# A change to a kernel

A Trainium2 kernel in raw Bass. Each change is traced through the code before it is run; then its result is given, and at the end why.

## The inputs

From the reference program:

~~~python
D_MODEL = 1024
BATCH = 1
SEQ = 256
DEPTH = 2
GRID_W = 64
CTX_LEN = 256
N_MIXERS = 2
HEAD_DIM = 64
N_HEADS = D_MODEL // HEAD_DIM
A_KV_HEADS = 4
A_GROUPS = N_HEADS // A_KV_HEADS
A_WINDOW = 128
A_BLOCK = 128
A_INNER = N_HEADS * HEAD_DIM
A_KV_DIM = A_KV_HEADS * HEAD_DIM
A_IN_DIM = 2 * A_INNER + 2 * A_KV_DIM
B_KH_MAX = 8
B_KW = 16
B_QW = 16
B_REG_W = 2 * B_KW
B_INNER = N_HEADS * HEAD_DIM
B_IN_DIM = 4 * B_INNER
ROPE_BASE = 10000.0
LN_EPS = 1e-5
NEG_INF = -1e30
DEEPNORM_ALPHA = (2.0 * DEPTH) ** 0.25
DEEPNORM_BETA = (8.0 * DEPTH) ** -0.25
N_LAYERS_A = (DEPTH + 1) // 2
N_LAYERS_B = DEPTH // 2
DEPTH_2 = 1
D_MIX = D_MODEL
D_ATTN = D_MIX // 2
N_HEADS_2 = D_ATTN // HEAD_DIM
D_CONV = D_MIX - D_ATTN
D_IN = 3 * D_ATTN + 2 * D_CONV
CONV_WIDTH = 31
DILATED_BRANCHES = ((128, 1), (512, 4), (2048, 16))
ATTN_BLOCK = 128
N_GROUPS = 4
EXPERTS_PER_GROUP = 8
N_EXPERTS = N_GROUPS * EXPERTS_PER_GROUP
TOP_K_INNER = 2
D_EXPERT = D_MODEL // 2
MOE_BLOCK = 256
def setup_inputs(seed=0):
    out = dict(first_inputs(seed))
    for name, value in second_inputs(seed + 1).items():
        if name != "x":
            out[name + "_2"] = value
    return out
def setup_inputs(seed=0):
    import zlib
    import numpy as np
    out = dict(_drawn_inputs(seed))
    spreads = {}
    factors = {'b_ada': 8.0,
     'a_sink': 8.0,
     'b_rel_bias': 4.073,
     'b_mod_2': 5.274,
     'g_norm1_2': 8.0,
     'conv_b_2': 6.868,
     'conv_ln_g_2': 8.0,
     'conv_ln_b_2': 8.0,
     'g_norm2_2': 4.923,
     'b_router_group_2': 8.0,
     'b_router_expert_2': 8.0}
    for name, (base, spread) in spreads.items():
        noise = np.random.default_rng([zlib.crc32(name.encode()), seed]).standard_normal(out[name].shape)
        drawn = base * np.exp(spread * noise) if base else spread * noise
        out[name] = __import__('jax').numpy.asarray(drawn.astype(out[name].dtype))
    for name, factor in factors.items():
        out[name] = (out[name] * factor).astype(out[name].dtype)
    return out
~~~

## The kernel

This version passes the check below. Parts that the changes do not touch are left out, as marked.

~~~python
from contextlib import ExitStack
import numpy as np
import concourse.bass as bass
from concourse import mybir
F32 = mybir.dt.float32
I32 = mybir.dt.int32
ACT = mybir.ActivationFunctionType
ALU = mybir.AluOpType
AX = mybir.AxisListType
P = 128
D = 1024
KT = D // P
S = 256
C = 256
T = S + C
NH = 16
HD = 64
KVH = 4
GRID_W = 64
KW = 16
REL_W, REL_H = 2 * KW - 1, 15
PADW = 2 * GRID_W - 1
BROWS = 6
# ... lines 24 to 35 left out
def const_layout():
    at, n = {}, 0
    for name, w in (("ident", P), ("fold", 3), ("eps", 2), ("mean", P), ("before", P), ("dist", 2 * S),
                    ("mult", 2 * S), ("col", GRID_W), ("slot", CAP), ("desc", NE),
# ... lines 40 to 43 left out
def constants():
    at, n = const_layout()
    out = np.zeros((P, n), np.float32)
    def put(name, a):
        out[:, at[name][0]:at[name][1]] = np.asarray(a, np.float32).reshape(a.shape[0], -1)
# ... lines 49 to 61 left out
    sub = np.arange(P) % HD
# ... lines 63 to 73 left out
    put("col", np.where((kc >= first) & (kc < first + KW), 0.0, -BIG)[:, ::-1])
    put("slot", np.tile(np.arange(CAP), (P, 1)))
    put("desc", np.tile(NE - np.arange(NE), (P, 1)))
    put("fold", np.arange(P)[:, None] % 32 == np.arange(3)[None, :])
# ... lines 78 to 86 left out
def chunk_plan():
    plan = []
    for stage, src, l, columns in (
            ("ada0", "w_ada", 0, range(4)), ("a_in", "a_w_in", 0, range(3)),
            ("ada0", "w_ada", 0, (4, 5)),
            ("a_in", "a_w_in", 0, (3, 4)),
            ("ada1", "w_ada", 1, range(4)), ("a_out", "a_w_out", 0, range(2)), ("ada1", "w_ada", 1, (4, 5)),
            ("b_in", "b_w_in", 0, range(8)),
            ("mod_a", "w_mod_2", 0, range(4)), ("b_out", "b_w_out", 0, range(2)), ("mod_a", "w_mod_2", 0, (4, 5)),
            ("c_in", "w_in_2", 0, (4, 3, 0, 1, 2)),
            ("mod_b", "w_mod_2", 0, range(6, 12)), ("c_out", "w_out_2", 0, range(2))):
        plan += [(stage, src, l, c) for c in columns]
# ... lines 99 to 132 left out
AHEAD = 3
def halves(un, n):
    return sum(-(-len(u[3]) // 2) for u in un[:n])
def build(nc, IN, consts_dram, relpad, out):
    CA, CN = const_layout()
    with ExitStack() as ctx:
        def sb(name, shape, dt=F32):
            return ctx.enter_context(nc.sbuf_tensor(name, shape, dt))
# ... lines 141 to 145 left out
        H = sb("H", [P, KT, T])
        U = sb("U", [P, KT * T])
        Q = sb("Q", [P, KT * T])
        G = sb("G", [P, KT * T])
        K = sb("K", [P, KT * T])
        prob = sb("prob", [P, AHEAD, 2 * T])
        probT = sb("probT", [P, 2 * T])
# ... lines 153 to 156 left out
        mod = sb("mod", [P, 2, 24, 2])
# ... lines 158 to 164 left out
        ps = ctx.enter_context(nc.psum_tensor("ps", [P, 8, 512], F32))
# ... lines 166 to 173 left out
        ident, meanm, before = cs("ident"), cs("mean"), cs("before")
        eps_ln, eps_rms = cs("eps")[:, 0:1], cs("eps")[:, 1:2]
        xrows = Q[:, :].rearrange("p (t f) -> p t f", t=4)
        vrows = K[:, 0:2 * P].rearrange("p (t f) -> p t f", t=2)
        crows = K[0:CONV_W, 512:512 + HID]
        uT = U[:, :].rearrange("p (j t) -> p j t", j=KT)
# ... lines 180 to 182 left out
        kTa = K[:, 0:1024].rearrange("p (j t) -> p j t", j=2)
        kSa = K[:, 1024:2048].rearrange("p (j t) -> p j t", j=2)
        va = K[:, 2048:3072].rearrange("p (t f) -> p t f", t=4)
        qTb = Q[:, 0:2048].rearrange("p (j t) -> p j t", j=KT)
        gTb = Q[:, 2048:4096].rearrange("p (j t) -> p j t", j=KT)
        kTb = K[:, :].rearrange("p (j t) -> p j t", j=KT)
        vb = G[:, :].rearrange("p (t f) -> p t f", t=4)
        sq = Q[:, :].rearrange("p (j t) -> p j t", j=KT)
        rstd = prob[:, 0, 0:512]
        mixT = U[:, 0:2048].rearrange("p (j t) -> p j t", j=KT)
        h1T = U[:, 2048:4096].rearrange("p (j t) -> p j t", j=KT)
        qTc = K[:, 0:1024].rearrange("p (j t) -> p j t", j=4)
        kTc = K[:, 1024:2048].rearrange("p (j t) -> p j t", j=4)
        vcr = K[:, 2048:3072].rearrange("p (t f) -> p t f", t=2)
        sigb = K[:, 3072:4096].rearrange("p (j t) -> p j t", j=4)
        GLU_W = CONV_W - 1 + S
        glu = G[:, 0:4 * GLU_W].rearrange("p (j t) -> p j t", j=4)
        convo = G[:, 2048:3072].rearrange("p (j t) -> p j t", j=4)
        csq = G[:, 3072:4096].rearrange("p (j t) -> p j t", j=4)
        sq2 = Q[:, 0:2048].rearrange("p (j t) -> p j t", j=KT)
        h2T = Q[:, 2048:4096].rearrange("p (j t) -> p j t", j=KT)
        yacc = U[:, 0:2048]
        h2rows = U[:, 2048:4096].rearrange("p (t f) -> p t f", t=2)
        pick = flat[:, 0:2 * P].rearrange("p (t s) -> p t s", t=2)
        wpick = flat[:, 2 * P:4 * P].rearrange("p (t s) -> p t s", t=2)
        wpickT = flat[:, 4 * P:6 * P]
        xg = prob[:, 0, :].rearrange("p (j s) -> p j s", j=KT)
# ... lines 210 to 216 stand in the diff
        rbias = flat[:, 9 * P:9 * P + 36]
        keysel = H[:, 0, S:S + 2 * NE].rearrange("p (t e) -> p t e", t=2)
        wsel = H[:, 1, S:S + 2 * NE].rearrange("p (t e) -> p t e", t=2)
        ones = H[:, 2, S:S + P]
        table_in = sem("table_in")
        cst_in, vec_in, sink_in = sem("cst_in"), sem("vec_in"), sem("sink_in")
        x_in, taps_in, taps_ok = [sem("x_in"), sem("ctx_in")], sem("taps_in"), sem("taps_ok")
        rel_in, rel_out, rel_zero = sem("rel_in"), sem("rel_out"), sem("rel_zero")
        full = [sem(f"full{i}") for i in range(SLOTS)]
        pe_vec, vec_ok = sem("pe_vec"), sem("vec_ok")
        pe_x, x_ok = sem("pe_x"), sem("x_ok")
        sil_ok = sem("sil_ok")
        st = {n: sem(n + "_done") for n in ("ada0", "a_in", "a_out", "ada1", "b_in", "b_out", "mod_a", "c_in",
                                            "c_out", "mod_b")}
        tk = {(n, e): sem(f"{n}_taken_{e}") for n in ("a_in", "b_in", "c_in") for e in ("act", "dve")}
        tk.update({(n, "dve"): sem(f"{n}_taken_dve") for n in ("a_out", "b_out", "c_out")})
        mod_ok, u_ok = sem("mod_ok"), sem("u_ok")
# ... lines 234 to 236 left out
        for L in "abc":
            for n in ("scores", "max", "exp", "prob", "turned", "copied", "pv", "o"):
                at[L, n] = sem(f"{L}_{n}")
# ... lines 240 to 254 left out
        row_ok, col_done = sem("row_ok"), sem("col_done")
        CHUNKS = {"ada0": 0, "ada1": 6, "mod_a": 12, "mod_b": 18}
# ... lines 257 to 262 left out
        UN = {L: units(L) for L in "abc"}
# ... lines 264 to 269 left out
        for s in ("ada0", "ada1", "mod_a", "mod_b"):
# ... lines 271 to 275 left out
        def chunk(n, c):
            second, first = isinstance(n, int) and n == 1, isinstance(n, int) and n == 0
            if second and c < SLOTS // 2:
                return (K, G, Q)[c][:, :].rearrange("p (k n) -> p k n", k=KT), extra_in, 16 * SLOTS // 2
# ... lines 280 to 284 left out
        def _(sp):
            def load_bias(heads):
                sp.wait_ge(rel_out, 16)
                sp.wait_ge(at["a", "max"], len(UN["a"]))
                for h in heads:
                    if h >= 4:
                        sp.wait_ge(bias_used, 2 * (h // 2 - 1))
                    for half in range(2):
                        first = (h * REL_H + BROWS - 1 - half) * PADW
                        src = bass.AP(relpad.tensor, first, [[1, GRID_W], [PADW, BROWS], [1, GRID_W]])
                        sp.dma_start(bias[half * 64:half * 64 + 64, h % 4].rearrange("p (r c) -> p r c", r=BROWS),
                                     src).then_inc(bias_in[h % 4], 16)
            CF = CA["mean"][0]
            sp.dma_start(cst[:, 0:CF], consts_dram[:, 0:CF]).then_inc(cst_in, 16)
            for n, (stage, src, l, c) in enumerate(PLAN):
                if n - SLOTS == PLACE["b_in"][2]:
                    load_bias(range(4))
                if n - SLOTS == PLACE["mod_a"][0]:
# ... lines 303 to 306 left out
                w = IN[src][l, :, c * COLS:(c + 1) * COLS].rearrange("(k p) n -> p k n", p=P)
# ... lines 308 to 331 left out
            def stream(n, pair):
                load_pair(n, pair * 2, lambda c: sp.wait_ge((gate_done, up_done, down_done)[c // 2], n))
            load_pair(2, 4, lambda c: sp.wait_ge(*((up_done, 1), (down_done, 1), (down_done, 1),
                                                   (up_done, 2), (down_done, 2), (down_done, 2))[c]))
            with sp.Fori(3, PAIRS) as pair:
                stream(pair, pair)
            sp.wait_ge(peak_ok, 1)
            most = sp.value_load(peak[:, :], min_val=0, max_val=S)
            with ExitStack() as passes:
                for r in range(1, PASSES):
                    passes.enter_context(sp.If(most > CAP * r))
                    with sp.Fori(0, PAIRS) as pair:
                        stream(r * PAIRS + pair, pair)
# ... lines 345 to 348 left out
        def _(pool):
# ... lines 350 to 362 left out
            def mask_bias(p):
                for h in (2 * p, 2 * p + 1):
                    pool.wait_ge(bias_in[h % 4], 32 * (h // 4 + 1))
                    tile = bias[:, h % 4].rearrange("p (r c) -> p r c", r=BROWS)
                    pool.tensor_tensor(tile, tile, cs("col").unsqueeze(1).broadcast_to([P, BROWS, GRID_W]),
# ... lines 368 to 376 left out
        def _(pe):
            mm, tr = nc.tensor.matmul, nc.tensor.transpose
# ... lines 379 to 396 left out
                        pe.wait_ge(x_ok, i - 3)
                    for t in range(2):
                        last = tr(ps[:, 1 + j % 4, t * P:(t + 1) * P], xrows[:, 2 * half + t, j * P:(j + 1) * P], ident)
                    last.then_inc(pe_x, 1)
            def stream(stage, c, bank):
                n = PLACE[stage][c]
                landed(n)
                for i in range(2):
                    for t in range(4):
                        k = 2 * t + i
                        last = mm(ps[32 * t:32 * t + 32, bank, :], sil[:, k, :], slot(n)[:, k, :],
                                  start=(i == 0), stop=(i == 1))
# ... lines 409 to 417 stand in the diff
                for c in chunks:
                    stream(stage, c, banks[c % 2])
                    if c != chunks[0]:
                        fold(stage, c - 1, v0, nv, to)
                fold(stage, chunks[-1], v0, nv, to)
            pe.wait_ge(sil_ok, 1)
            stream("ada0", 0, 5)
            turn_rows(0)
            stream("ada0", 1, 6)
            fold("ada0", 0, 0, 2, 7)
            turn_rows(1)
            turn_taps()
            stream("ada0", 2, 5)
            fold("ada0", 1, 0, 2, 7)
            stream("ada0", 3, 6)
            fold("ada0", 2, 0, 2, 7)
            fold("ada0", 3, 0, 2, 7)
            def in_proj(stage, src, widths, after=None):
                jobs = JOBS[stage]
                seen = -1
                for i, (kind, m, c, col, _) in enumerate(jobs):
# ... lines 439 to 446 left out
                    for k in range(KT):
# ... lines 448 to 450 left out
                        if kind == "v":
                            t = m[1] if stage == "b_in" else m
                            wid = 256 if stage == "a_in" else 512
                            last = mm(ps[:, b, 0:wid], src[:, k, t * P:(t + 1) * P], w[:, col:col + wid],
                                      start=(k == 0), stop=(k == KT - 1))
                        else:
                            wid = widths[kind]
                            last = mm(ps[:, b, 0:wid], w[:, col:col + P], src[:, k, 0:wid],
# ... lines 459 to 468 left out
            def beside(i):
                rotate(i)
                if i == 13:
                    pe.wait_ge(rope_ok, 10)
                    modulation("ada0", (4, 5), 0, 2, (5, 6), 4)
            def rotate(i):
                if 1 <= i <= 10:
                    r = i - 1
                    if r == 0:
                        pe.wait_ge(table_in, 32)
                    pe.wait_ge(tk["a_in", "act"], r + 1)
                    if r >= 2:
                        pe.wait_ge(rope_ok, r - 1)
                    src = qT[:, r, 0:S] if r < 8 else kTa[:, r - 8, 0:S]
                    mm(ps[:, 4 + r % 2, 0:S], rotm, src, start=True, stop=True).then_inc(rot_done, 1)
# ... lines 484 to 490 stand in the diff
                    if n >= 2:
                        pe.wait_ge(at[L, "exp"], n - 1)
                    for x in range(2):
                        h = 2 * p + x
# ... lines 495 to 502 stand in the diff
                        for x in range(2):
                            last = tr(ps[:, 4 + i // 2, (i % 2) * S + x * P:(i % 2) * S + (x + 1) * P],
                                      prob[:, n % AHEAD, x * T + i * P:x * T + (i + 1) * P], ident)
# ... lines 506 to 511 stand in the diff
                        if i % 2 == 0:
                            pe.wait_ge(at[L, "copied"], halves(un, n) + i // 2 + 1)
                        for x in range(2):
                            last = mm(ps[x * HD:(x + 1) * HD, 6 + n % 2, 0:P], v_of(2 * p + x, kt),
                                      probT[:, i * S + x * P:i * S + (x + 1) * P],
                                      start=(i == 0), stop=(i == len(kts) - 1))
                    last.then_inc(at[L, "pv"], 1)
            def half(h):
                return slice((h % 2) * HD, (h % 2) * HD + HD)
            def q_a(h, kind, qb):
                c0 = (0 if kind == "lat" else S) + qb * P
                return qT[half(h), h // 2, c0:c0 + P]
            def k_a(h, kts):
                kv = h // (NH // KVH)
                src = kTa if kv % 2 == h % 2 else kSa
                return src[half(h), kv // 2, kts[0] * P:(kts[-1] + 1) * P]
            def v_a(h, kt):
                kv = h // (NH // KVH)
                return va[:, kt, kv * HD:(kv + 1) * HD]
            pe.wait_ge(rope_ok, 10)
# ... lines 532 to 538 stand in the diff
                    if m % 4 == 0:
                        landed(n)
                    if m >= 4 and ks[0] == 0:
                        pe.wait_ge(tk[stage, "dve"], m - 3)
                    for k in ks:
                        last = mm(ps[:, m % 4, 0:width], slot(n)[:, k, (m % 4) * P:(m % 4 + 1) * P], src[:, k, 0:width],
                                  start=(k == 0), stop=(k == KT - 1))
                    if k == KT - 1:
                        last.then_inc(st[stage], 1)
                if late < KT:
                    for m in range(4):
                        part(m, range(late))
                    pe.wait_ge(nm["lnc", "out"], 4)
                    for m in range(4):
                        part(m, range(late, KT))
                for m in range(4 if late < KT else 0, KT):
                    part(m, range(KT))
            def feature_sum(bank, mat, src, n, width, ready, done):
                for j in range(n):
                    pe.wait_ge(ready, j + 1)
                    last = mm(ps[:, bank, 0:width], mat, src[:, j, 0:width], start=(j == 0), stop=(j == n - 1))
                last.then_inc(done, 1)
            def norm_stats(N, src, width, before, gates):
                feature_sum(4, meanm, H, KT, width, before, nm[N, "mean"])
                stage, v0, nv = gates
                for c in (4, 5):
                    stream(stage, c, (3, 6)[c % 2])
                feature_sum(5, meanm, src, KT, width, nm[N, "sq"], nm[N, "var"])
# ... lines 567 to 573 stand in the diff
            norm_stats("lna", sq, T, tk["a_out", "dve"], ("ada1", 0, 2))
            in_proj("b_in", uT, {"q": S, "k": T, "g": S})
            pe.wait_ge(tk["b_in", "dve"], sum(j[4] == "dve" for j in JOBS["b_in"]))
            pe.wait_ge(tk["b_in", "act"], sum(j[4] == "act" for j in JOBS["b_in"]))
# ... lines 578 to 586 stand in the diff
            norm_stats("lnb", sq, S, tk["b_out", "dve"], ("mod_a", 2, 1))
            feature_sum(4, meanm, sq2, KT, S, nm["rms1", "sq"], nm["rms1", "var"])
            in_proj("c_in", h1T, {"a": S, "b": S, "q": S, "k": S})
# ... lines 590 to 605 stand in the diff
            fold("mod_b", 4, 2, 1, 6)
            fold("mod_b", 5, 2, 1, 6)
            pe.wait_ge(at["c", "o"], len(UN["c"]))
            pe.wait_ge(nm["lnc", "std"], 1)
            out_proj("c_out", mixT, S, late=4)
            feature_sum(4, meanm, sq2, KT, S, nm["rms2", "sq"], nm["rms2", "var"])
            pe.wait_ge(rt_in, 64)
            for t in range(2):
                for k in range(KT):
                    if t == 0:
                        pe.wait_ge(nm["rms2", "out"], k + 1)
                    last = mm(ps[:, 0, t * 64:t * 64 + 36], h2T[:, k, t * P:(t + 1) * P], wr[:, k, :],
# ... lines 618 to 627 left out
            mm(ps[:, 5, 0:NE], before, sel[:, 0, :], start=True, stop=True)
            mm(ps[:, 5, NE:2 * NE], ones, sel[:, 0, :], start=True, stop=False)
            mm(ps[:, 5, NE:2 * NE], before, sel[:, 1, :], start=False, stop=True)
            mm(ps[:, 5, 64:64 + NE], ones, sel[:, 0, :], start=True, stop=False)
            mm(ps[:, 5, 64:64 + NE], ones, sel[:, 1, :], start=False, stop=True).then_inc(ranks, 1)
            def gather(n):
                pe.wait_ge(pick_ok, n + 1)
                for j in range(KT):
                    for t in range(2):
                        last = mm(ps[:, j // 4, (j % 4) * P:(j % 4 + 1) * P], h2rows[:, t, j * P:(j + 1) * P],
# ... lines 638 to 640 left out
            def scatter(n):
                pe.wait_ge(wturn_ok, n + 1)
                for m in range(KT):
                    last = mm(ps[:, (7, 2, 3, 0)[m // 2], (m % 2) * S:(m % 2 + 1) * S], yrows[:, m * P:(m + 1) * P],
# ... lines 645 to 647 left out
            def experts(r, pair, first=False, final=False):
# ... lines 649 to 653 left out
                for i, done in enumerate((gate_done, up_done)):
                    for x in range(2):
                        pe.wait_ge(*chunk(n, 2 * i + x)[1:])
                    for k in range(KT):
                        for x in range(2):
                            last = mm(ps[x * CAP:(x + 1) * CAP, 2 + i, :], xg[:, k, x * CAP:(x + 1) * CAP],
# ... lines 660 to 682 left out
                for k in range(4):
                    for c in range(2):
                        for x in range(2):
                            last = mm(ps[x * CAP:(x + 1) * CAP, 5 + c, :], hidT[:, k, x * CAP:(x + 1) * CAP],
# ... lines 687 to 718 left out
        def _(act):
            a = nc.scalar.activation
            row = 0
            for name, n in VEC:
                src = IN[name]
                names = "a b" if len(src.shape) == 2 else "b"
                flat = src.rearrange("a b -> (a b)") if len(src.shape) == 2 else src
                r, t = row % P, row // P
                act.dma_start(vrows[r:r + n, t, :], flat.rearrange("(r f) -> r f", f=P)).then_inc(vec_in, 16)
                row += n
            act.dma_start(crows, IN["conv_w_2"][0]).then_inc(taps_in, 16)
            act.dma_start(sink[:, :], IN["a_sink"].broadcast_to([P, NH])).then_inc(sink_in, 16)
            act.wait_ge(cst_in, 16)
            act.wait_ge(vec_ok, 1)
            act.wait_ge(sil_zero, 1)
            a(sil[:, :, 0:3], vec[:, 0:3 * KT].rearrange("p (v k) -> p k v", v=3), ACT.Silu).then_inc(sil_ok, 1)
# ... lines 735 to 743 stand in the diff
                for i, (kind, m, _, _, eng) in enumerate(jobs):
                    if stage == "a_in" and i == 14:
                        mod_rows("ada0", (4, 5), (5, 6))
                    if eng == "act":
                        act.wait_ge(st[stage], i + 1)
                        how(kind, m, i % 4).then_inc(tk[stage, "act"], 1)
            def from_a(kind, m, b):
                if kind == "q":
                    return a(qT[:, m, :], ps[:, b, :], ACT.Copy, scale=HD ** -0.5)
                if kind == "k":
# ... lines 754 to 760 stand in the diff
                    act.wait_ge(at[L, "max"], n + 1)
                    if n >= AHEAD:
                        act.wait_ge(at[L, "turned"], n - AHEAD + 1)
                    s = soft[:, n % 4]
                    for x in range(2):
                        last = a(prob[:, n % AHEAD, x * T:x * T + w], ps[:, 2 * (n % 2) + x, 0:w], ACT.Exp,
                                 bias=s[:, 1, x:x + 1], accum_out=None if L == "c" else s[:, 2, x:x + 1])
                    for x in range(2 if L == "a" else 0):
                        h = 2 * un[n][0] + x
                        last = a(s[:, 3, x:x + 1], sink[:, h:h + 1], ACT.Exp, bias=s[:, 1, x:x + 1])
# ... lines 771 to 776 stand in the diff
                    if n >= 1:
                        act.wait_ge(at[L, "pv"], n)
                    for i in range(0, kts, 2):
                        w = min(2, kts - i) * S
# ... lines 781 to 788 stand in the diff
                    a(dst[:, j, 0:width], src[:, j, 0:width], ACT.Square).then_inc(nm[N, "sq"], 1)
            def root(N, bank, width, eps, scale=1.0):
                act.wait_ge(nm[N, "var"], 1)
                a(rstd[:, 0:width], ps[:, bank, 0:width], ACT.Sqrt, bias=eps, scale=scale).then_inc(nm[N, "std"], 1)
            def norm_stats(N, stage, width):
                squares(N, H, sq, KT, width, nm[N, "cent"])
                mod_rows(stage, (4, 5), (3, 6))
                root(N, 5, width, eps_ln)
            norm_stats("lna", "ada1", T)
            for j in range(KT):
                act.wait_ge(scaled, j + 1)
                a(uT[:, j, 0:S], H[:, j, 0:S], ACT.Identity, scale=mod[:, 1, 8 + j, 0:1], bias=mod[:, 1, j, 0:1])
                a(uT[:, j, S:T], H[:, j, S:T], ACT.Identity, scale=mod[:, 1, 8 + j, 1:2], bias=mod[:, 1, j, 1:2]
                  ).then_inc(u_ok, 1)
            def from_b(kind, m, b):
                if kind == "q":
                    return a(qTb[:, m, :], ps[:, b, 0:S], ACT.Copy, scale=HD ** -0.5)
                if kind == "k":
                    return a(kTb[:, m, :], ps[:, b, :], ACT.Copy)
                if kind == "v":
# ... lines 809 to 822 stand in the diff
            def rms_out(N, base, dst, gain_of, shift_of):
                for j in range(KT):
                    act.wait_ge(scaled, base + j + 1)
                    if shift_of:
                        ins = a(dst[:, j, 0:S], dst[:, j, 0:S], ACT.Identity, scale=gain_of(j), bias=shift_of(j))
                    else:
                        ins = a(dst[:, j, 0:S], dst[:, j, 0:S], ACT.Copy, scale=gain_of(j))
                    ins.then_inc(nm[N, "out"], 1)
            rms_out("rms1", KT, h1T, lambda j: gain[:, 0, j:j + 1], lambda j: mod2[:, j:j + 1])
            def from_c(kind, m, b):
                if kind == "b":
                    return a(sigb[:, m, :], ps[:, b, 0:S], ACT.Sigmoid)
                if kind == "q":
                    return a(qTc[:, m, :], ps[:, b, 0:S], ACT.Copy, scale=HD ** -0.5)
                if kind == "k":
# ... lines 838 to 845 stand in the diff
            root("lnc", 2, S, eps_rms, scale=float(D // HID))
            mod_rows("mod_b", (5,), (3, 5))
            for j in range(4):
                act.wait_ge(acc2_ok, j + 1)
                a(mixT[:, 4 + j, :], convo[:, j, :], ACT.Silu, scale=vc("conv_ln_g_2", j),
                  bias=vc("conv_ln_b_2", j)).then_inc(nm["lnc", "out"], 1)
            squares("rms2", H, sq2, KT, S, tk["c_out", "dve"])
            root("rms2", 4, S, eps_rms)
            rms_out("rms2", 2 * KT, h2T, lambda j: gain[:, 1, j:j + 1], lambda j: mod2[:, 24 + j:25 + j])
            def take_rows(b):
                act.wait_ge(h2r_turn, b + 1)
                dst = h2rows[:, b // 2, :].rearrange("q (j p) -> q j p", j=KT)[:, :, (b % 2) * 64:(b % 2 + 1) * 64]
                a(dst, ps[:, 1 + b, :].rearrange("q (p j) -> q j p", j=KT), ACT.Copy).then_inc(h2r_ok, 1)
# ... lines 859 to 866 left out
            def take_gather(n):
                act.wait_ge(gath, n * 2 + 1)
                a(xg[:, 0:4, :], ps[:, 0, :], ACT.Copy).then_inc(xg_act, 1)
            def experts(r, pair, final=False):
# ... lines 871 to 876 left out
                a(hidT[:, :, :], ps[:, 4, :], ACT.Copy).then_inc(hidT_ok, 1)
                act.wait_ge(wturn, n + 1)
                a(wpickT, ps[:, 4, 0:2 * P], ACT.Copy).then_inc(wturn_ok, 1)
                act.wait_ge(down_done, n + 1)
                a(yrows[:, 0:512], ps[:, 5, :], ACT.Copy).then_inc(yr_act, 1)
# ... lines 882 to 896 left out
            for b in range(0, 4, 2):
                act.wait_ge(oturn, b + 1)
                a(outrows[:, b // 2, 0:512], ps[:, b, :], ACT.Copy).then_inc(orow_ok, 1)
        @block.vector
        def _(dve):
# ... lines 902 to 924 left out
            def take_modulation(l):
                stage = f"ada{l}"
                dve.wait_ge(col_done, CHUNKS[stage] + 4)
                if l == 0:
                    dve.wait_ge(vec_ok, 1)
                step(take_columns(l, 0, 16))
                settle()
                v.tensor_scalar(mod[:, l, 8:16, :], mod[:, l, 8:16, :], 1.0, None, ALU.add).then_inc(mod_ok, 1)
                dve.wait_ge(mod_ok, 2 * l + 1)
            def take_gates(l):
                dve.wait_ge(col_done, CHUNKS[f"ada{l}"] + 6)
                step(take_columns(l, 16, 24))
# ... lines 937 to 945 stand in the diff
                    step(v.tensor_scalar(uT[:, j, 0:S], H[:, j, 0:S], mod[:, l, 8 + j, 0:1], mod[:, l, j, 0:1],
                                         ALU.mult, ALU.add))
                    v.tensor_scalar(uT[:, j, S:T], H[:, j, S:T], mod[:, l, 8 + j, 1:2], mod[:, l, j, 1:2],
                                    ALU.mult, ALU.add).then_inc(u_ok, 1)
            take_modulation(0)
            dve.wait_ge(x_ok, 2 * KT)
            modulate(0)
            tmp = probT[:, 0:512].rearrange("p (a t) -> p a t", a=2)
            dve.wait_ge(table_in, 32)
            dve.wait_ge(rel_out, 16)
            def rope(r):
# ... lines 957 to 975 left out
            def attention(L, prepare):
                un = UN[L]
                def row_max(n):
                    p, kind, qb, kts = un[n]
                    dve.wait_ge(at[L, "scores"], n + 1)
# ... lines 981 to 983 left out
                    if L == "a":
                        step(v.tensor_reduce(s[:, 0, :], sc, AX.X, ALU.max, negate=True))
                        settle()
                        v.tensor_tensor(s[:, 1, :], s[:, 0, :], negsink[:, 2 * p:2 * p + 2], ALU.min
                                        ).then_inc(at[L, "max"], 1)
                    else:
                        v.tensor_reduce(s[:, 1, :], sc, AX.X, ALU.max, negate=True).then_inc(at[L, "max"], 1)
                def sums(n):
                    w = len(un[n][3]) * P
                    s = soft[:, n % 4]
                    dve.wait_ge(at[L, "exp"], n + 1)
                    if L == "a":
                        step(v.tensor_tensor(s[:, 2, :], s[:, 2, :], s[:, 3, :], ALU.add))
                        settle()
                    if L == "c":
                        qb = un[n][2]
                        mult = cs("mult")[:, qb * S:qb * S + w]
                        for x in range(2):
                            pr = prob[:, n % AHEAD, x * T:x * T + w]
# ... lines 1003 to 1007 left out
                    for x in range(2):
                        pr = prob[:, n % AHEAD, x * T:x * T + w]
                        last = v.tensor_scalar(pr, pr, s[:, 4, x:x + 1], None, ALU.mult)
                    last.then_inc(at[L, "prob"], 1)
                def take_out(n):
                    p, kind, qb, _ = un[n]
                    dve.wait_ge(at[L, "pv"], n + 1)
                    src = ps[:, 6 + n % 2, 0:P]
                    c0 = (0 if kind == "lat" else S) + qb * P
                    if L == "a":
                        o = v.tensor_tensor(oT[:, p, c0:c0 + P], src, gT[:, p, c0:c0 + P], ALU.mult)
                    elif L == "b":
                        o = v.tensor_tensor(oT[:, p, c0:c0 + P], src, gTb[:, p, c0:c0 + P], ALU.mult)
                    else:
                        o = v.tensor_copy(mixT[:, p, c0:c0 + P], src)
                    o.then_inc(at[L, "o"], 1)
# ... lines 1024 to 1063 left out
            attention("a", mask_a)
            def residual(stage, l, parts):
                dve.wait_ge(mod_ok, 2 * l + 2)
                for m in range(KT):
# ... lines 1068 to 1070 left out
                    for i, (c0, c1) in enumerate(parts):
                        ins = v.scalar_tensor_tensor(H[:, m, c0:c1], ps[:, m % 4, c0:c1], mod[:, l, 16 + m, i:i + 1],
                                                     H[:, m, c0:c1], ALU.mult, ALU.add)
# ... lines 1074 to 1086 left out
            def scale_all(dst, src, w):
                for j in range(KT):
                    v.tensor_tensor(dst[:, j, 0:w], src[:, j, 0:w], rstd[:, 0:w], ALU.mult).then_inc(scaled, 1)
            take_modulation(1)
            part = probT[:, 0:16].rearrange("p (j c) -> p j c", c=2)
            g0, b0 = (vec[:, VAT[x]:VAT[x] + KT] for x in ("ln_g", "ln_b"))
            step(v.tensor_tensor(part, mod[:, 1, 8:16, :], b0.unsqueeze(2).broadcast_to([P, KT, 2]), ALU.mult))
            settle()
            step(v.tensor_tensor(mod[:, 1, 0:8, :], mod[:, 1, 0:8, :], part, ALU.add))
            step(v.tensor_tensor(mod[:, 1, 8:16, :], mod[:, 1, 8:16, :], g0.unsqueeze(2).broadcast_to([P, KT, 2]),
                                 ALU.mult))
            settle()
            residual("a_out", 0, ((0, S), (S, T)))
            center("lna", T)
            dve.wait_ge(nm["lna", "sq"], KT)
            scale_all(H, H, T)
# ... lines 1103 to 1108 left out
            jobs = JOBS["b_in"]
            for i, (kind, m, _, _, eng) in enumerate(jobs):
                if eng == "dve":
                    dve.wait_ge(st["b_in"], i + 1)
                    dst = kTb[:, m, :] if kind == "k" else vb[:, m[1], m[0] * 512:(m[0] + 1) * 512]
                    v.tensor_copy(dst, ps[:, i % 4, :]).then_inc(tk["b_in", "dve"], 1)
            attention("b", bias_b)
            def take_mod2(chunk, col, m0, m1, bank):
                dve.wait_ge(col_done, chunk)
                return v.tensor_tensor(mod2[:, m0:m1], ps[:, bank, col:col + m1 - m0],
                                       vec[:, VAT["b_mod_2"] + m0:VAT["b_mod_2"] + m1], ALU.add).then_inc(mod_ok, 1)
            def gains(i, name, col):
# ... lines 1121 to 1127 stand in the diff
            center("lnb", S)
            dve.wait_ge(nm["lnb", "sq"], KT)
            for j in range(KT + 1):
                if j < KT:
                    step(v.tensor_tensor(H[:, j, 0:S], H[:, j, 0:S], rstd[:, 0:S], ALU.mult))
                if j >= 1:
                    dve.wait_ge(dve_step, steps[0] - (j < KT))
                    i = j - 1
                    v.tensor_scalar(H[:, i, 0:S], H[:, i, 0:S], vc("ln_g", 8 + i), vc("ln_b", 8 + i),
                                    ALU.mult, ALU.add).then_inc(nm["lnb", "out"], 1)
            take_mod2(CHUNKS["mod_a"] + 6, 16, 16, 24, 7)
            dve.wait_ge(nm["lnb", "out"], KT)
# ... lines 1140 to 1146 left out
                                ).then_inc(tk["c_in", "dve"], 1)
            dve.wait_ge(tk["c_in", "dve"], 4)
            base = steps[0]
            for j in range(4):
                step(v.tensor_scalar(convo[:, j, :], glu[:, j, 0:S], conv_taps[:, j, 0:1], vc("conv_b_2", j),
                                     ALU.mult, ALU.add))
            for k in range(1, CONV_W):
                for j in range(4):
                    dve.wait_ge(dve_step, base + 4 * (k - 1) + j + 1)
                    ins = v.scalar_tensor_tensor(convo[:, j, :], glu[:, j, k:k + S], conv_taps[:, j, k:k + 1],
                                                 convo[:, j, :], ALU.mult, ALU.add)
                    if k < CONV_W - 1:
# ... lines 1159 to 1166 stand in the diff
            dve.wait_ge(conv_ok, 4)
            for j in range(4):
                v.tensor_tensor(convo[:, j, :], convo[:, j, :], probT[:, 0:S], ALU.subtract
                                ).then_inc(nm["lnc", "cent"], 1)
            dve.wait_ge(nm["lnc", "std"], 1)
            step(v.reciprocal(rstd[:, 0:S], rstd[:, 0:S]))
# ... lines 1173 to 1180 stand in the diff
                v.scalar_tensor_tensor(H[:, m, 0:S], ps[:, m % 4, 0:S], mod2[:, 16 + m:17 + m], H[:, m, 0:S],
                                       ALU.mult, ALU.add).then_inc(tk["c_out", "dve"], 1)
            dve.wait_ge(tk["c_out", "dve"], KT)
            invert("rms2", S)
            scale_all(h2T, H, S)
            def rr(i):
                return route[:, i, :].rearrange("p (t e) -> p t e", t=2)
            def r8(i):
                return route[:, i, 0:8].rearrange("p (t g) -> p t g", t=2)
            def r2(i, a=0):
                return route[:, i, a:a + 2]
            def bc(x, n):
# ... lines 1193 to 1311 left out
def kernel(**inputs):
# ... lines 1313 to 1318 left out
    for name in _INS:
        a = _np.ascontiguousarray(inputs[name])
        arrays[f"in_{name}"] = a
        aps[name] = nc.dram_tensor(f"in_{name}", a.shape, _mybir.dt.from_np(a.dtype), kind="ExternalInput").ap()
    arrays["in_consts"] = constants()
    consts = nc.dram_tensor("in_consts", arrays["in_consts"].shape, _mybir.dt.float32, kind="ExternalInput").ap()
    relpad = nc.dram_tensor("relpad", (NH * REL_H, PADW), _mybir.dt.float32, kind="Internal").ap()
# ... lines 1326 to 1329 left out
~~~

## The check

Each version is built for the chip and then run in the instruction-level simulator with its race detector on. The run must end, and the outputs must be finite and agree with the reference within bounds. A version can fail by a data race, a semaphore race, a deadlock, NaN or inf, wrong values, a read of memory that it has not written, or a refusal by the build. The simulator fills memory that was never written with NaN and refuses most reads of bytes that still belong to an earlier tile.

## Change 1, to the kernel above

~~~diff
--- before.py
+++ after.py
@@ -210,7 +210,15 @@
         yrows = probT[:, :]
         hidT = prob[:, 1, 0:512].rearrange("p (k s) -> p k s", k=4)
         sgl, hid = prob[:, 2, 0:512], prob[:, 2, 512:1024]
-        modrow = prob[:, 1, :].rearrange("p (b n) -> p b n", b=2)
+        EARLY = {"ada1": 2, "mod_a": 2, "mod_b": 3}
+        rows_after = prob[:, 1, :].rearrange("p (b n) -> p b n", b=2)
+        rows_beside = {"ada1": K[:, 3072:4096].rearrange("p (b n) -> p b n", b=2),
+                       "mod_a": U[:, :].rearrange("p (b i t) -> p b i t", b=4, i=2)[:, 0:2, :, S:T],
+                       "mod_b": U[:, 2048:3584].rearrange("p (b n) -> p b n", b=3)}
+        def modrow(stage, c):
+            if c < EARLY.get(stage, 0):
+                return rows_beside[stage][:, c]
+            return rows_after[:, c % 2, :]
         route = probT[:, :].rearrange("p (r n) -> p r n", n=2 * 32)
         outrows = Q[:, 0:2048].rearrange("p (t f) -> p t f", t=2)
         wr = flat[:, 6 * P:6 * P + KT * 36].rearrange("p (j n) -> p j n", j=KT)
@@ -409,9 +417,11 @@
                 last.then_inc(st[stage], 1)
             def fold(stage, c, v0, nv, bank):
                 pe.wait_ge(row_ok, CHUNKS[stage] + c + 1)
+                row = modrow(stage, c)
                 for m in range(4):
-                    col = (4 * c + m) * nv
-                    last = mm(ps[:, bank, col:col + nv], modrow[:, c % 2, m * P:(m + 1) * P],
+                    col = (S if stage != "ada0" and c < 4 else 0) + (4 * c + m) * nv
+                    part = row[:, m // 2, (m % 2) * P:(m % 2 + 1) * P] if len(row.shape) == 3 else row[:, m * P:(m + 1) * P]
+                    last = mm(ps[:, bank, col:col + nv], part,
                               cs("fold")[:, v0:v0 + nv], start=True, stop=True)
                 last.then_inc(col_done, 1)
             def modulation(stage, chunks, v0, nv, banks, to):
@@ -484,7 +494,7 @@
             pe.wait_ge(taps_ok, 1)
             in_proj("a_in", uT, {"q": T, "k": T, "g": T}, beside)
             pe.wait_ge(mod_ok, 2)
-            def attention(L, q_of, k_of, v_of):
+            def attention(L, q_of, k_of, v_of, stage, v0, nv):
                 un = UN[L]
                 def scores(n):
                     p, kind, qb, kts = un[n]
@@ -495,8 +505,11 @@
                         last = mm(ps[:, 2 * (n % 2) + x, 0:len(kts) * P], q_of(h, kind, qb), k_of(h, kts),
                                   start=True, stop=True)
                     last.then_inc(at[L, "scores"], 1)
-                for n in range(AHEAD):
+                for n in range(2):
                     scores(n)
+                for c in range(EARLY[stage]):
+                    stream(stage, c, (6, 7, 5)[c])
+                scores(2)
                 for n, (p, kind, qb, kts) in enumerate(un):
                     pe.wait_ge(at[L, "prob"], n + 1)
                     for i in range(len(kts)):
@@ -506,6 +519,9 @@
                     last.then_inc(at[L, "turned"], 1)
                     if n + AHEAD < len(un):
                         scores(n + AHEAD)
+                    if n == 0:
+                        for c in range(EARLY[stage]):
+                            fold(stage, c, v0, nv, 6)
                     if n >= 2:
                         pe.wait_ge(at[L, "o"], n - 1)
                     for i, kt in enumerate(kts):
@@ -532,7 +548,7 @@
             pe.wait_ge(swap_ok, 2)
             pe.wait_ge(tk["a_in", "dve"], 4)
             pe.wait_ge(tk["a_in", "act"], 18)
-            attention("a", q_a, k_a, v_a)
+            attention("a", q_a, k_a, v_a, "ada1", 0, 2)
             def out_proj(stage, src, width, late=KT):
                 def part(m, ks):
                     n = PLACE[stage][m // 4]
@@ -567,7 +583,7 @@
                 for c in (4, 5):
                     fold(stage, c, v0, nv, 7)
             pe.wait_ge(at["a", "o"], len(UN["a"]) - 1)
-            modulation("ada1", range(4), 0, 2, (4, 5), 6)
+            modulation("ada1", range(2, 4), 0, 2, (4, 5), 6)
             pe.wait_ge(at["a", "o"], len(UN["a"]))
             out_proj("a_out", oT, T)
             pe.wait_ge(mod_ok, 3)
@@ -578,9 +594,9 @@
             pe.wait_ge(mod_ok, 4)
             attention("b", lambda h, kind, qb: qTb[half(h), h // 2, qb * P:(qb + 1) * P],
                       lambda h, kts: kTb[half(h), h // 2, 0:len(kts) * P],
-                      lambda h, kt: vb[:, kt, h * HD:(h + 1) * HD])
+                      lambda h, kt: vb[:, kt, h * HD:(h + 1) * HD], "mod_a", 2, 1)
             pe.wait_ge(at["b", "o"], len(UN["b"]) - 1)
-            modulation("mod_a", range(4), 2, 1, (4, 5), 6)
+            modulation("mod_a", range(2, 4), 2, 1, (4, 5), 6)
             pe.wait_ge(at["b", "o"], len(UN["b"]))
             out_proj("b_out", oT, S)
             pe.wait_ge(mod_ok, 5)
@@ -590,16 +606,15 @@
             pe.wait_ge(tk["c_in", "act"], sum(j[4] == "act" for j in JOBS["c_in"]))
             pe.wait_ge(tk["c_in", "dve"], 4)
             pe.wait_ge(mod_ok, 6)
-            modulation("mod_b", range(3), 2, 1, (5, 6), 7)
-            pe.wait_ge(mod_ok, 7)
             attention("c", lambda h, kind, qb: qTc[half(h), h // 2, qb * P:(qb + 1) * P],
                       lambda h, kts: kTc[half(h), h // 2, 0:len(kts) * P],
-                      lambda h, kt: vcr[:, kt, h * HD:(h + 1) * HD])
+                      lambda h, kt: vcr[:, kt, h * HD:(h + 1) * HD], "mod_b", 2, 1)
             pe.wait_ge(at["c", "o"], len(UN["c"]) - 1)
             stream("mod_b", 3, 5)
             pe.wait_ge(conv_ok, 4)
             feature_sum(4, meanm, convo, 4, S, conv_ok, nm["lnc", "mean"])
             stream("mod_b", 4, 3)
+            pe.wait_ge(mod_ok, 7)
             fold("mod_b", 3, 2, 1, 6)
             feature_sum(2, meanm, csq, 4, S, nm["lnc", "sq"], nm["lnc", "var"])
             stream("mod_b", 5, 5)
@@ -735,9 +750,13 @@
             def mod_rows(stage, chunks, banks):
                 for c in chunks:
                     act.wait_ge(st[stage], c + 1)
-                    if c >= 2:
+                    if c >= 2 + EARLY.get(stage, 0):
                         act.wait_ge(col_done, CHUNKS[stage] + c - 1)
-                    a(modrow[:, c % 2, :], ps[:, banks[c % 2], :], ACT.Copy).then_inc(row_ok, 1)
+                    row = modrow(stage, c)
+                    src = ps[:, banks[c % len(banks)], :]
+                    if len(row.shape) == 3:
+                        src = src.rearrange("p (i t) -> p i t", i=2)
+                    a(row, src, ACT.Copy).then_inc(row_ok, 1)
             mod_rows("ada0", range(4), (5, 6))
             def evac_in(stage, how):
                 jobs = JOBS[stage]
@@ -754,7 +773,7 @@
                     return a(kTa[:, m, :], ps[:, b, :], ACT.Copy)
                 return a(gT[:, m, :], ps[:, b, :], ACT.Silu)
             evac_in("a_in", from_a)
-            def attention(L):
+            def attention(L, stage):
                 un = UN[L]
                 def exps(n):
                     w = len(un[n][3]) * P
@@ -771,6 +790,7 @@
                     last.then_inc(at[L, "exp"], 1)
                 exps(0)
                 exps(1)
+                mod_rows(stage, range(EARLY[stage]), (6, 7, 5))
                 for n in range(len(un)):
                     kts = len(un[n][3])
                     act.wait_ge(at[L, "turned"], n + 1)
@@ -781,8 +801,8 @@
                         a(probT[:, i * S:i * S + w], ps[:, 4 + i // 2, 0:w], ACT.Copy).then_inc(at[L, "copied"], 1)
                     if n + 2 < len(un):
                         exps(n + 2)
-            attention("a")
-            mod_rows("ada1", range(4), (4, 5))
+            attention("a", "ada1")
+            mod_rows("ada1", range(2, 4), (4, 5))
             def squares(N, src, dst, n, width, ready, base=0):
                 for j in range(n):
                     act.wait_ge(ready, base + j + 1)
@@ -809,14 +829,14 @@
                     return a(vb[:, m[1], m[0] * 512:(m[0] + 1) * 512], ps[:, b, :], ACT.Copy)
                 return a(gTb[:, m, :], ps[:, b, 0:S], ACT.Silu)
             evac_in("b_in", from_b)
-            attention("b")
+            attention("b", "mod_a")
             act.dma_start(wr[:, :, 0:NG], IN["w_router_group_2"][0].rearrange("(k p) n -> p k n", p=P)
                           ).then_inc(rt_in, 16)
             act.dma_start(wr[:, :, NG:NG + NE], IN["w_router_expert_2"][0].rearrange("(k p) n -> p k n", p=P)
                           ).then_inc(rt_in, 16)
             act.dma_start(rbias[:, 0:NG], IN["b_router_group_2"].broadcast_to([P, NG])).then_inc(rt_in, 16)
             act.dma_start(rbias[:, NG:NG + NE], IN["b_router_expert_2"].broadcast_to([P, NE])).then_inc(rt_in, 16)
-            mod_rows("mod_a", range(4), (4, 5))
+            mod_rows("mod_a", range(2, 4), (4, 5))
             norm_stats("lnb", "mod_a", S)
             squares("rms1", H, sq2, KT, S, nm["lnb", "out"])
             root("rms1", 4, S, eps_rms)
@@ -838,8 +858,7 @@
                     return a(kTc[:, m, :], ps[:, b, 0:S], ACT.Copy)
                 return a(vcr[:, m, :], ps[:, b, :], ACT.Copy)
             evac_in("c_in", from_c)
-            mod_rows("mod_b", range(3), (5, 6))
-            attention("c")
+            attention("c", "mod_b")
             mod_rows("mod_b", (3,), (3, 5))
             squares("lnc", convo, csq, 4, S, nm["lnc", "cent"])
             mod_rows("mod_b", (4,), (3, 5))
@@ -937,9 +956,9 @@
                 settle()
                 v.tensor_scalar(mod[:, l, 16:24, :], mod[:, l, 16:24, :], 1.0 / ALPHA, None, ALU.mult).then_inc(mod_ok, 1)
             def take_columns(l, c0, c1):
-                bank = (7, 4)[c0 > 0] if l == 0 else (6, 7)[c0 > 0]
+                bank, off = ((7, 4)[c0 > 0], 0) if l == 0 else ((6, 7)[c0 > 0], S if c0 == 0 else 0)
                 b = vec[:, VAT["b_ada"] + 24 * l + c0:VAT["b_ada"] + 24 * l + c1]
-                return v.tensor_tensor(mod[:, l, c0:c1], ps[:, bank, 2 * c0:2 * c1].rearrange("p (m c) -> p m c", c=2),
+                return v.tensor_tensor(mod[:, l, c0:c1], ps[:, bank, off + 2 * c0:off + 2 * c1].rearrange("p (m c) -> p m c", c=2),
                                        b.unsqueeze(2).broadcast_to([P, c1 - c0, 2]), ALU.add)
             def modulate(l):
                 for j in range(KT):
@@ -1121,7 +1140,7 @@
                 step(v.scalar_tensor_tensor(gain[:, i, :], mod2[:, col:col + KT], 1.0,
                                             vec[:, VAT[name]:VAT[name] + KT], ALU.add, ALU.mult))
                 settle()
-            take_mod2(CHUNKS["mod_a"] + 4, 0, 0, 16, 6)
+            take_mod2(CHUNKS["mod_a"] + 4, S, 0, 16, 6)
             dve.wait_ge(mod_ok, 5)
             gains(0, "g_norm1_2", 8)
             residual("b_out", 1, ((0, S),))
@@ -1159,8 +1178,8 @@
                         step(ins)
                     else:
                         ins.then_inc(conv_ok, 1)
-            take_mod2(CHUNKS["mod_b"] + 3, 0, 24, 36, 7)
             attention("c", bias_c)
+            take_mod2(CHUNKS["mod_b"] + 3, S, 24, 36, 6)
             dve.wait_ge(nm["lnc", "mean"], 1)
             step(v.tensor_scalar(probT[:, 0:S], ps[:, 4, 0:S], float(D // HID), None, ALU.mult))
             settle()
@@ -1173,8 +1192,9 @@
             settle()
             for j in range(4):
                 v.tensor_tensor(convo[:, j, :], convo[:, j, :], rstd[:, 0:S], ALU.mult).then_inc(acc2_ok, 1)
-            take_mod2(CHUNKS["mod_b"] + 6, 12, 36, 48, 6)
-            dve.wait_ge(mod_ok, 8)
+            take_mod2(CHUNKS["mod_b"] + 4, S + 12, 36, 40, 6)
+            take_mod2(CHUNKS["mod_b"] + 6, 16, 40, 48, 6)
+            dve.wait_ge(mod_ok, 9)
             gains(1, "g_norm2_2", 32)
             for m in range(KT):
                 dve.wait_ge(st["c_out"], m + 1)
~~~

### Trace

1. Inventory, in the diff's order.
- `modrow` becomes a function. The rows of `ada1` c=0,1 go to K[:,3072:4096], those of `mod_a` c=0,1 to the S:T halves of U, those of `mod_b` c=0..2 to U[:,2048:3584], and the rest to prob[:,1].
- `fold` puts chunks c<4 (not `ada0`) at column S+(4c+m)*nv and splits a 3-D row.
- PE `attention` streams the early chunks to banks 6, 7, 5 after scores(1). It folds them into bank 6 at n=0, before PV.
- Three `modulation` calls shrink or vanish, and the wait on `mod_ok` 7 moves.
- ACT `mod_rows` gets a new threshold, `c % len(banks)` and a rearrange. It is called inside `attention` after exps(1).
- DVE `take_columns` and `take_mod2` get S offsets. The `mod_b` take moves after attention c, and the last take splits in two, with `mod_ok` 9.

2. Shapes. K's tail gives [P,2,512], and `[:, c]` is 2-D. U has 4096 columns, so b=4, i=2, t=512. The slice 0:2, :, S:T then `[:, c]` is [P,2,256], and the PSUM source is rearranged to the same shape. Fold part m=3 is row[:,1,128:256], correct. U[:,2048:3584] is 3 x 512. PE reads SBUF and ACT writes it, so the operands are legal.

3. Do the new rows overwrite live data? For a, `kTa`, `kSa` and `va` end at 3072, so the tail of K is free among the printed views. For b, `uT` is dead after `b_in`: ACT writes only after exps(1), which needs scores issued behind in_proj. The definition of `oT` is left out; if it is U in the layout of `uT`, b writes only columns below S. For c, the rows cover `h1T`, whose last reader `c_in` precedes scores(0), while `mixT` ends at 2048. These close on the printed lines.

4. First trips of attention. PE issues scores(0) to banks 0,1 and scores(1) to 2,3, then streams to 6,7 (and 5 for c). Scores(2) waits for `exp` 1. ACT runs exps(0), exps(1) and then `mod_rows`, needing `st` 1, 2 (3), which PE gives without waiting on ACT. At n=0 PE transposes into bank 4 (and 5 for wider units), and scores(3) waits for `exp` 2. ACT reaches exps(2) after `turned` 1 and the copies, and its max needs scores(2). The folds wait for `row_ok`, already on its way. There is no cycle.

5. Bank use at n=0. Fold c=0 writes bank 6 after row_ok CHUNKS+1, when ACT has finished reading 6 and may be reading 7. Fold c=1 waits for the next row, so PV(1) in bank 7 comes after that read. For c, units hold at most two key tiles (`w` fits the S-wide `mult`), so only bank 4 is turned, and bank 5 is free for chunk 2.
PV uses bank 6 columns 0:128 and the folds use 256 and up. A later start=True clears written bits over the bank but keeps its data, as the Trainium skill's page "PSUM — Partial Sum Buffer" states. The folds are complete single matmuls, so their values survive.

6. Weight loads. PLAN indices: ada1 11..14, b_in 19..26, mod_a 27..30, mod_b 40..45. `c < SLOTS // 2` indexing three buffers suggests SLOTS is 6. The first `load_bias` comes before n=27 and waits for `rel_out` and for attention a. The second comes before n=33, after mod_a 0 and 1 are loaded. Waiting for `bias_used` there blocks nothing attention b needs. The lines of the slot waits are left out.

7. Do the row buffers in prob[:,1] hold? ada1 c=2,3 take slots 0,1. c=4 meets c>=4 and waits for col_done CHUNKS+3, fold 2 done. For mod_b, c=3 takes slot 1, c=4 slot 0, and c=5 waits for CHUNKS+4, fold 3 done. This is right. PE's in-order stream 2 or 3 puts `st` after the last transposes of prob.

8. Columns. ada1: 256..287, and the DVE reads off+0:off+32, matching. Gates: fold c=4 at 32 in bank 7, read at 2*16. mod_a: 256..271, matching. mod_b: c=0..2 at 256..267; c=3 at 268..271, read at S+12; c=4,5 at 16..23, read at 16. `mod_ok` counts 7, 8, 9 fit the wait for 9.

9. First mod_b take: `take_mod2(CHUNKS["mod_b"] + 3, S, 24, 36, 6)` after attention c. Meanwhile PE writes banks 5, 4 and 3, then `pe.wait_ge(mod_ok, 7)` precedes `fold("mod_b", 3, 2, 1, 6)`. That read is ordered against the fold.

10. Second take: `take_mod2(CHUNKS["mod_b"] + 4, S + 12, 36, 40, 6)`. Is it ordered against folds 4 and 5, which also write bank 6? CHUNKS is 18, so DVE waits for col_done 22, given by fold 3. PE then does feature_sum in bank 2, stream 5 in bank 5, and `fold("mod_b", 4, 2, 1, 6)`, waiting only for row_ok 23. Row 4 is copied by ACT before `root("lnc", ...)`.
DVE gets to its read after `std`, the reciprocal and four multiplies. During this PE runs stream 5, fold 4 and, after ACT copies row 5, fold 5. Neither fold waits for `mod_ok` 8, `acc2_ok` or anything else behind the DVE read, and the read does not wait for col_done 23 or 24. So a VectorE read of bank 6, all partitions, and TensorE writes to bank 6 are unordered.

11. Do disjoint columns (268..271 against 16..23) save it? The same PSUM page says two engines in one bank and quadrant collide even at different addresses, and asks for a guard by bank. The removed single take waited for CHUNKS+6, after both folds. Values would be right if no collision struck, since the bytes do not overlap.

12. Rest: the third take waits for 24, all folds done. The a and b `take` calls wait for four folds, and PE waits for mod_ok 3 or 5 before bank 6 is streamed again by chunk 5. Both are ordered.

13. Weighing: the early rows, folds and counts hold on the printed lines. The one fault is step 10, the DVE read of bank 6 after col_done 22 against folds 4 and 5. It should be reported as a PSUM bank conflict; the remaining doubt is whether the detector sees it at disjoint columns. The forecast is a data race.

Verdict before the run: it fails with a data race (chance of passing: 24 in 100).

### Result

The version failed with a data race.

~~~text
PsumBankConflict: PSUM bank conflict (core 0): DVE READ(ps) and the earlier PE WRITE(ps) both use PSUM bank 6, partitions 0-31, and nothing orders them: the earlier instruction is PE instruction #1884 and engine DVE is only synchronized with PE instructions through #1872.
Prior Instruction I-2831 :  PE Matmult out=[dt.float32@ps_set+3091:[[4096, 128], [1, 1]]] in=[dt.float32@cst_set+130:[[1573, 128], [1, 1]], dt.float32@prob_set+1408:[[3072, 128], [1, 128]]] start_tensor_calc=True stop_tensor_calc=True tile_size=(128, 128) tile_position=(0, 0)  update:S[col_done]++1
Current Instruction I-6784 : DVE TensorTensor wait:S[col_done]>=22 out=[dt.float32@mod2_set+36:[[48, 128], [1, 4]]] in=[dt.float32@ps_set+3340:[[4096, 128], [1, 4]], dt.float32@vec_set+164:[[188, 128], [1, 4]]] op=AluOpType.add  update:S[mod_ok]++1
~~~

## Trying a fix

Step 10 found it: the DVE TensorTensor waiting for col_done>=22 reads bank 6, while PE #1884, a Matmult updating col_done, lies past the synchronized #1872. The read must wait for CHUNKS["mod_b"] + 6, that is 24, which the following take already awaits.

~~~diff
--- before.py
+++ after.py
@@ -1193,5 +1193,5 @@
             for j in range(4):
                 v.tensor_tensor(convo[:, j, :], convo[:, j, :], rstd[:, 0:S], ALU.mult).then_inc(acc2_ok, 1)
-            take_mod2(CHUNKS["mod_b"] + 4, S + 12, 36, 40, 6)
+            take_mod2(CHUNKS["mod_b"] + 6, S + 12, 36, 40, 6)
             take_mod2(CHUNKS["mod_b"] + 6, 16, 40, 48, 6)
             dve.wait_ge(mod_ok, 9)
~~~

At col_done 24 folds 3, 4 and 5 are complete, so both final reads of bank 6 follow them. No deadlock arises: DVE has already raised acc2_ok, and the next take waits for 24 anyway. The mod_ok counts stay 7, 8 and 9, and columns 268 to 271 keep their values. The first take is guarded by mod_ok 7. What remains is a hidden fault in left-out lines or later phases. Chance of passing: 88 in 100.

The patched version passed the check.

The pass confirms that waiting for `col_done` 24 puts the read behind folds 4 and 5, and that the counts of `mod_ok` up to 9 end without deadlock; the patched version was not run on a chip. It cures the fault with no order that the next take did not already need. It gives up the overlap of reading fold 3's columns during folds 4 and 5. The read need not wait for 24, as the try says it must: a wait of PE for `mod_ok` 8 before `fold("mod_b", 4, 2, 1, 6)` would order the two the other way, since DVE reaches that read without folds 4 and 5. That form was not run.

## Why change 1 failed

The deciding rule goes by bank and quadrant, not by bytes. The Trainium skill's page "PSUM — Partial Sum Buffer" reports a TensorE write beside a VectorE read at disjoint columns raising `PSUM_COLLISION`, with wrong data read. Before the change, one take waited for `CHUNKS["mod_b"] + 6` and so followed both folds. On a chip the early read can return wrong data if the two accesses overlap in time.

The trace in hindsight. The forecast of a data race was right. Step 10 decided it: count 22 for the read, `row_ok` 23 for fold 4, and nothing between them. Step 11 gave the right rule, bank rather than bytes. Recounting the PLAN indices, fold columns, `mod_ok` 7 to 9 and the thresholds in steps 6 to 9 gives the same numbers.

The message settles step 13's doubt: disjoint columns are flagged. It names fold 4; that fold 5 would conflict too follows from the code, but no run showed it alone. Step 6 rested on a guessed SLOTS and left-out slot waits, and step 3 partly on the unseen `oT`. The pass of the patched version supports both in the simulator.

To carry over. When one PSUM read is split so that part of it waits for an earlier semaphore count, check every later write by another engine into the same bank and quadrant, even at other columns, for an order with the early read.
